# A change to a kernel

A Trainium2 kernel in raw Bass. Each change is traced through the code before it is run; then its result is given, and at the end why.

## The inputs

From the reference program:

~~~python
D_MODEL = 1024
BATCH = 1
SEQ = 128
DEPTH = 2
DEC_BATCH = 1
DEC_SEQ = 128
PAST_LEN = 128
GRID_W = 64
N_EVEN = (DEPTH + 1) // 2
N_ODD = DEPTH // 2
N_DIR = 2
HY_W = D_MODEL // 2
HY_ORDER = 2
HY_BANDS = 16
HY_EMB = 1 + 2 * HY_BANDS
HY_FF = 64
ML_W = D_MODEL // 2
ML_HEADS = 4
ML_HD = ML_W // ML_HEADS
ML_CHUNK = 64
EVEN_IN = 3 * HY_W + 4 * ML_W + N_DIR * 2 * ML_HEADS
ATT_HEADS = 16
ATT_HD = D_MODEL // ATT_HEADS
ATT_KV = 4
ATT_G = ATT_HEADS // ATT_KV
WINDOW = 128
QBLOCK = 128
ROPE_BASE = 10000.0
ODD_IN = (ATT_HEADS + 2 * ATT_KV) * ATT_HD
D_FF = 2816
N_EXPERTS = 8
TOP_K = 2
EPS = 1e-6
NEG = -1e30
kernel_name = "hyena_mlstm_swa_moe_diffusion_step"
~~~

The reference program's inputs, by name, type and shape:

~~~text
x_prompt: float32 [1, 128, 1024]
x_sample: float32 [1, 128, 1024]
state_C: float32 [1, 1, 2, 4, 128, 128]
state_n: float32 [1, 1, 2, 4, 128]
state_m: float32 [1, 1, 2, 4]
cache_k: float32 [1, 1, 4, 128, 64]
cache_v: float32 [1, 1, 4, 128, 64]
c: float32 [1, 1024]
c_ctx: float32 [1024]
norm1_g: float32 [2, 1024]
norm2_g: float32 [2, 1024]
w_ada: float32 [2, 1024, 6144]
b_ada: float32 [2, 6144]
ev_w_in: float32 [1, 1024, 3600]
ev_conv: float32 [1, 3, 1536]
hy_w1: float32 [1, 33, 64]
hy_b1: float32 [1, 64]
hy_w2: float32 [1, 64, 64]
hy_b2: float32 [1, 64]
hy_w3: float32 [1, 64, 2048]
hy_freq: float32 [1, 2, 64]
hy_d: float32 [1, 2, 512]
ml_b_gate: float32 [1, 2, 2, 4]
ml_norm_g: float32 [1, 4, 128]
ev_w_out: float32 [1, 1024, 1024]
ff_w1: float32 [1, 1024, 2816]
ff_w3: float32 [1, 1024, 2816]
ff_w2: float32 [1, 2816, 1024]
at_w_qkv: float32 [1, 1024, 1536]
at_q_g: float32 [1, 64]
at_k_g: float32 [1, 64]
at_sink: float32 [1, 16]
at_w_out: float32 [1, 1024, 1024]
moe_w_router: float32 [1, 1024, 8]
moe_b_router: float32 [1, 8]
moe_w1: float32 [1, 8, 1024, 2816]
moe_w3: float32 [1, 8, 1024, 2816]
moe_w2: float32 [1, 8, 2816, 1024]
~~~

## The kernel

This version passes the check below. Parts that the changes do not touch are left out, as marked.

~~~python
from contextlib import ExitStack
import concourse.bass as bass
import numpy as np
from concourse import mybir
ALU = mybir.AluOpType
ACT = mybir.ActivationFunctionType
F32 = mybir.dt.float32
F32R = mybir.dt.float32r
I32 = mybir.dt.int32
AX = mybir.AxisListType.X
P = 128
D = 1024
KD = D // P
G = 2
T = 128
# ... lines 16 to 20 left out
NE = 8
# ... lines 22 to 107 left out
def trunk(nc, a, o):
    with ExitStack() as ctx:
# ... lines 110 to 114 left out
        bank = [ctx.enter_context(nc.psum_tensor(f"bank{i}", [P, 512], F32)) for i in range(8)]
# ... lines 116 to 124 left out
        xr_hi = sb("xr_hi", [P, G, D], F32R)
# ... lines 126 to 145 left out
        msm = sb("msm", [P, 96])
        mlx = sb("mlx", [ROWS, 2])
        flag = sb("flag", [1, 1], I32)
# ... lines 149 to 151 left out
        Psel = sb("sel", [P, G, 2 * T], F32R)
# ... lines 153 to 162 left out
        xr_lo = sb("xr_lo", [P, G, D], F32R)
        x_hi2 = sb("x_hi2", [P, KD, T], F32R)
        hF = Gb[:, :, :].rearrange("p g n -> p (g n)").rearrange("p (k n) -> p k n", k=KD)
        def C(name, rows=P):
            at, n = CONST_COLS[name]
            return cst[0:rows, at:at + n]
        ident = C("ident")
# ... lines 170 to 242 left out
        dve = sem("dve_chain")
# ... lines 244 to 265 left out
        hT_a = sem("modulated_by_act")
        hT_d = sem("modulated_by_dve")
# ... lines 268 to 321 left out
        r_e = sem("router_exp")
        r_sel = sem("router_selected")
        r_pos = sem("router_positions")
        r_ok = sem("router_tables")
        hr_mm = sem("token_rows_turned")
        hr_t = sem("token_rows_high_taken")
        hr_l = sem("token_rows_low_taken")
# ... lines 329 to 344 left out
        h_g = sem("hidden_gated")
# ... lines 346 to 423 left out
        def high_of(eng, n):
# ... lines 425 to 430 left out
            nc.scalar.copy(w_hi[:, t % SPL, c], place[:, c]).then_inc(hi_ok, 1)
        def low_of(eng, n):
# ... lines 433 to 435 left out
            nc.vector.tensor_tensor(w_lo[:, t % SPL, c], raw_slot(n)[0][:, c], w_hi[:, t % SPL, c].bitcast(F32),
                                    ALU.subtract).then_inc(lo_ok, 1)
# ... lines 438 to 489 left out
        def _(sp):
# ... lines 491 to 521 left out
            def experts(r):
                f = experts_of(r)
                for n, (kind, t) in enumerate(order(f)):
                    e, c = t // NCH, t % NCH
                    if r == 0 and n < RAW:
                        tile_free(sp, MOE0 + n - RAW)
                    elif r == 0 and n < RAWX:
                        sp.wait_ge(used, sp_of(AOUT) + 1)
                        sp.wait_ge(stored_kv, 32)
                    else:
                        sp.wait_ge(lo_ok, n_split(f, n - RAWX))
                    load(f[2] + n, kind, c, lambda r, n: e1[e, :, r, n], lambda r, n: e3[e, :, r, n],
                         lambda i: e2[e, :, i, :])
            experts(0)
            sp.wait_ge(r_ok, 1)
# ... lines 537 to 543 left out
        def _(pool):
# ... lines 545 to 570 left out
            gp.dma_start(msm[:, 64:72], a["moe_b_router"].to_broadcast([P, NE])).then_inc(ld_r, 16)
            pool.wait_ge(x_l, 4)
            gp.dma_start(skip, a["hy_d"].rearrange("a o n -> a (o n)")).then_inc(ld_h2, 16)
            for w in range(3):
                if w:
                    pool.wait_ge(cv_ok, 2 * w)
                gp.dma_start(convw, a["ev_conv"][0][:, HW * w:HW * w + HW].rearrange("(a w) n -> a w n", a=1)
                             .to_broadcast([P, 3, HW])).then_inc(ld_cw, 16)
# ... lines 579 to 594 left out
            gp.dma_start(qkg[:, 0:64], a["at_q_g"].to_broadcast([P, AHD])).then_inc(ld_at, 16)
            gp.dma_start(qkg[:, 64:128], a["at_k_g"].to_broadcast([P, AHD])).then_inc(ld_at, 16)
            gp.dma_start(sinkb, a["at_sink"].to_broadcast([P, QH])).then_inc(ld_at, 16)
        @block.scalar
        def _(eng):
            sc = nc.scalar
            n_chain = [0]
            def link(ins):
                n_chain[0] += 1
                ins.then_inc(act, 1)
                eng.wait_ge(act, n_chain[0])
            eng.dma_start(crow[0:KD, :], a["c_ctx"].rearrange("(k p) -> k p", p=P)).then_inc(ld_c, 16)
            eng.dma_start(crow[KD:2 * KD, :], a["c"].rearrange("a (k p) -> (a k) p", p=P)).then_inc(ld_c, 16)
# ... lines 608 to 616 left out
            sc.copy(condz[:, :, 30:32], turned_c).then_inc(cond_s, 1)
            def high(n):
                high_of(eng, n)
            def stage_rows(p):
# ... lines 621 to 623 left out
                sc.copy(stage[:], bank[2][:, :]).then_inc(ada_stg, 1)
            n_warm = [0]
            def warm(fn):
                n_warm[0] += 1
                sc.activation(warmed[:, n_warm[0]:n_warm[0] + 1], C("one"), fn)
            def norm_root(i):
# ... lines 630 to 634 left out
                for g in range(G):
# ... lines 636 to 639 left out
                    c = slice(2 * i + g, 2 * i + g + 1)
                    link(sc.activation(xn[:, g, :], x[:, g, :], ACT.Square, accum_out=ssq[:, c]))
                    sc.activation(rt[:, c], ssq[:, c], ACT.Sqrt, bias=C("eps"), scale=1.0 / D).then_inc(n_rt, 1)
            def take_turned(s, norm):
                if norm is None:
                    for q in range(4):
                        g, h = q // 2, q % 2
                        eng.wait_ge(turned, 4 * s + q + 1)
                        sc.copy(x_hi[:, 4 * h:4 * h + 4, T * g:T * g + T],
                                bank[4 + q][:, :].rearrange("p (j n) -> p j n", j=4)).then_inc(x_h, 1)
                    return
                l, part = norm % 2, 3 * (norm // 2)
                eng.wait_ge(modc_ok, 1 if norm == 0 else 2)
                n = 2 * MODULATED.index(s)
                for h in range(2):
                    eng.wait_ge(turned, 4 * s + h + 1)
                    for j in range(4):
                        k = 4 * h + j
                        ins = sc.activation(hF[:, k, 0:T], bank[4 + h][:, P * j:P * j + P], ACT.Identity,
                                            bias=modc[:, l, part, k, 0:1], scale=sca[:, norm, k, 0:1])
                    ins.then_inc(hT_a, 1)
                    if s < 5:
                        k4 = slice(4 * h, 4 * h + 4)
                        eng.wait_ge(hT_a, n + h + 1)
                        sc.copy(x_hi[:, k4, 0:T], hF[:, k4, 0:T]).then_inc(x_h, 1)
                        eng.wait_ge(hT_d, n + h + 1)
                        sc.copy(x_hi[:, k4, T:2 * T], hF[:, k4, T:2 * T]).then_inc(x_h, 1)
            def gate_rows_out(s):
                for q in range(4):
                    eng.wait_ge(gbm, 4 * s + q + 1)
                    sc.copy(Gb[:, q // 2, 512 * (q % 2):512 * (q % 2) + 512], bank[4 + q][:, :]).then_inc(gbt, 1)
# ... lines 671 to 679 left out
            def hidden_high(f, c):
                for g in range(f[0]):
                    b, _, turn = unit_at(f, c, g)
                    eng.wait_ge(h_t, n_unit(f, c, g))
                    sc.copy(g_hi[:, b, :], turn[:, 0:TW]).then_inc(gh_ok, 1)
            def take_rows(f, t):
                eng.wait_ge(used, n_split(f, at_w(f, t)))
                sc.copy(y_hi[:, 0:512], bank[4][:, :])
                sc.copy(y_hi[:, 512:D], bank[5][:, :]).then_inc(y_a, 1)
# ... lines 689 to 705 left out
            def two_heads(dst, i):
                return lambda b: sc.copy(dst[:, 2 * i:2 * i + 2, :], b[:, :].rearrange("p (h n) -> p h n", h=2))
# ... lines 708 to 714 left out
            def block_of(dst, c0):
                return lambda g, b: sc.copy(dst[:, g, c0:c0 + 512], b[:, :])
# ... lines 717 to 719 left out
            def take_spectra(q):
                eng.wait_ge(f_spec, q + 1)
                sc.copy(spec[:, q // 3, q % 3, :], bank[4 + q % 2][:, :]).then_inc(f_spt, 1)
# ... lines 723 to 735 left out
            take_turned(0, 0)
            high(IN[1])
            take_proj(0, lambda b: sc.copy(gcol, b[0:16, 0:G * T]))
# ... lines 739 to 751 left out
            sc.activation(rowq[:, 8, :], rowq[:, 3, :], ACT.Ln, bias=C("one", ROWS)).then_inc(g_f, 1)
# ... lines 753 to 788 left out
            for d in range(NDIR):
                eng.wait_ge(cs_ok, d + 1)
                sc.copy(cout[:, d, :], bank[4 + d][:, :]).then_inc(cs_t, 1)
            sc.copy(sml[:, 240:248], bank[3][:, 288:296]).then_inc(cs_t, 1)
            eng.wait_ge(hs_q, 1)
            sc.activation(sml[:, 40:48], sml[:, 32:40], ACT.Sqrt, bias=C("eps"), scale=1.0 / HD).then_inc(hs_r, 1)
            eng.wait_ge(cs_t, 3)
            eng.dma_start(o["C"][0, 0].rearrange("d h i j -> i (d h) j"),
# ... lines 797 to 800 left out
            high(OUT[1])
            take_turned(1, None)
            high(OUT[2])
            gate_rows_out(0)
            high(OUT[3])
# ... lines 806 to 813 stand in the diff
                    gate_rows_out(1)
            high(QKV0)
            hidden_high(FFN0, NCH - 1)
# ... lines 817 to 824 stand in the diff
                    sc.activation(sqs[:, g, 512 * w:512 * w + n], b[:, 0:n], ACT.Square)
                    return sc.copy(qkv[:, g, 512 * w:512 * w + 512], b[:, :])
                return take
            def take_queries(w):
                for g in range(G):
                    eng.wait_ge(at_t, 3 + 2 * w + g + 1)
                    sc.copy(aqT[:, 4 * w:4 * w + 4, T * g:T * g + T],
                            bank[4 + 2 * g + w][:, :].rearrange("p (j n) -> p j n", j=4)).then_inc(at_ta, 1)
            stats = sml[:, 0:48].rearrange("p (g n) -> p g n", g=G)
            for b, w in enumerate(QKV_BLOCKS):
# ... lines 835 to 839 left out
                sc.activation(c, c, ACT.Sqrt, bias=C("eps"), scale=1.0 / AHD).then_inc(q_rt, 1)
# ... lines 841 to 851 left out
            for v in range(KV):
# ... lines 853 to 864 left out
                for q in range(3):
                    n = 3 * v + q
                    eng.wait_ge(pt_mm, n + 1)
                    if v >= 2 and q == 0:
                        eng.wait_ge(pv_mm, v - 1)
                    sc.copy(PTb[v % 2][:, 512 * q:512 * q + 512], bank[6 + n % 2][:, :]).then_inc(pt_t, 1)
            take_turned(4, None)
            for n in range(AOUT + 3, AOUT + 6):
# ... lines 873 to 884 stand in the diff
            def gathered(n, j, both):
                eng.wait_ge(gj_h, 4 * n + j + 1)
                got = bank[gather_banks(j, both)[0]][:, :].rearrange("p (k s t) -> p k s t", k=2, s=2)
                for i in range(2):
                    x_, _, at = own_input(NCH * (2 * n + i))
                    ins = sc.copy(x_[:, 2 * j:2 * j + 2, at:at + T], got[:, :, i, :])
                ins.then_inc(gx_h, 1)
            def experts(r):
                f = experts_of(r)
                if r:
                    for n in range(SPL):
                        ffn_high(f, n)
                for j in range(4):
                    gathered(PAIRS * r, j, True)
                for t in range(NCHE):
                    e, c = t // NCH, t % NCH
                    chunk(f, t)
                    if r == 0 and e == 0 and c in (1, 2):
                        for q in (2 * c - 2, 2 * c - 1):
                            eng.wait_ge(gbm, 12 + q + 1)
                            sc.copy(Gb[:, q // 2, 512 * (q % 2):512 * (q % 2) + 512], bank[2 + q % 2][:, :]
                                    ).then_inc(gbt, 1)
                    if c == 3:
                        eng.wait_ge(st_mm, NE * r + e + 1)
                        sc.copy(PselT[e % 2][:], bank[2][:, 0:G * T]).then_inc(st_t, 1)
                    if e % 2 and e < NE - 1 and 6 <= c < 10:
# ... lines 911 to 918 stand in the diff
            eng.wait_ge(fin, 1)
            for g, name in enumerate(("y_prompt", "y_sample")):
                eng.dma_start(o[name][0], x[:, g, :]).then_inc(stored, 16)
        @block.vector
        def _(eng):
            v_ = nc.vector
            n_chain = [0]
            def link(ins):
                n_chain[0] += 1
                ins.then_inc(dve, 1)
                eng.wait_ge(dve, n_chain[0])
            def bc(ap, n):
                return ap.unsqueeze(len(ap.shape)).to_broadcast([*ap.shape, n])
# ... lines 932 to 935 left out
            def range_reduce(n):
                s = sinb[0:64, :, :]
                link(v_.tensor_scalar(s[:, 1, :], s[:, 0, :], 1.0 / TWO_PI, RND, ALU.mult, ALU.add))
                link(v_.tensor_scalar(s[:, 1, :], s[:, 1, :], RND, None, ALU.subtract))
                c1 = float(np.float32(6.28125))
                c2 = float(np.float32(1.9350051879882812e-03))
                c3 = float(TWO_PI - 6.28125 - 1.9350051879882812e-03)
                link(v_.scalar_tensor_tensor(s[:, 2, :], s[:, 1, :], -c1, s[:, 0, :], ALU.mult, ALU.add))
                link(v_.scalar_tensor_tensor(s[:, 0, :], s[:, 1, :], -c2, s[:, 2, :], ALU.mult, ALU.add))
                link(v_.scalar_tensor_tensor(s[:, 2, :], s[:, 1, :], -c3, s[:, 0, :], ALU.mult, ALU.add))
                v_.tensor_scalar(s[:, 3, :], s[:, 2, :], -3.1415925, 3.1415925, ALU.max, ALU.min).then_inc(f_arg, 1)
            def filter_args(n):
                eng.wait_ge(f_mm, n + 1)
                link(v_.tensor_scalar(sinb[0:64, 0, :], bank[3][0:64, 256 + P * n:256 + P * n + P], hyp[:, 64 + n:65 + n],
                                      hyp[:, 66 + n:67 + n], ALU.add, ALU.mult))
                range_reduce(n)
            def normalised(r):
                eng.wait_ge(f_mm, 4 + r)
                scale, t0, t1 = mags[:, r, :], taps[:, 2 * r, :], taps[:, 2 * r + 1, :]
                link(v_.reciprocal(scale, bank[6 + r][:, :]))
                v_.tensor_tensor(t0, t0, scale, ALU.mult)
                link(v_.tensor_tensor(t1, t1, scale, ALU.mult))
                link(v_.tensor_tensor(t0[0:1], t0[0:1], skip[:, 512 * r:512 * r + 512], ALU.add))
                keep = C("keep")
                link(v_.scalar_tensor_tensor(scale, t1, keep[:, 0:1], t0, ALU.mult, ALU.add))
                v_.scalar_tensor_tensor(t1, t1, keep[:, 1:2], t0, ALU.mult, ALU.add).then_inc(f_nrm, 1)
            def magnitudes(r):
                eng.wait_ge(f_abs, r + 1)
                v_.tensor_tensor(mags[:, r, :], mags[:, r, :], magb[:, r, :], ALU.add).then_inc(f_sum, 1)
            def mod_columns(p, m0, m1):
# ... lines 966 to 970 left out
                return v_.tensor_tensor(kept, made[:, m0 - PHASES[p][0]:m1 - PHASES[p][0]], bc(bias, G), ALU.add)
            def mod_scales(l, i):
                return v_.scalar_tensor_tensor(sca[:, l + 2 * i], modc[:, l, 1 + 3 * i], 1.0,
                                               bc(ngc[:, l + 2 * i, :], G), ALU.add, ALU.mult)
            def norm_rows(i):
                for g in range(G):
                    c = slice(2 * i + g, 2 * i + g + 1)
                    eng.wait_ge(n_rt, 2 * i + g + 1)
                    link(v_.reciprocal(rstd[:, c], rt[:, c]))
                    v_.tensor_scalar(xn[:, g, :], x[:, g, :], rstd[:, c], None, ALU.mult).then_inc(rows_ok, 1)
            def take_turned(s, norm):
                if norm is None:
                    for q in range(4):
                        g, h = q // 2, q % 2
                        part = slice(4 * h, 4 * h + 4), slice(T * g, T * g + T)
                        eng.wait_ge(x_h, inputs_split(s) - 3 + q)
                        v_.tensor_tensor(x_lo[:, part[0], part[1]], bank[4 + q][:, :].rearrange("p (j n) -> p j n", j=4),
                                         x_hi[:, part[0], part[1]].bitcast(F32), ALU.subtract).then_inc(x_l, 1)
                    return
                l, part = norm % 2, 3 * (norm // 2)
                for h in range(2):
                    eng.wait_ge(turned, 4 * s + 2 + h + 1)
                    if h == 0:
                        eng.wait_ge(modc_ok, 1 if norm == 0 else 2)
                    for j in range(4):
                        k = 4 * h + j
                        ins = v_.tensor_scalar(hF[:, k, T:2 * T], bank[6 + h][:, P * j:P * j + P],
                                               sca[:, norm, k, 1:2], modc[:, l, part, k, 1:2], ALU.mult, ALU.add)
                    ins.then_inc(hT_d, 1)
                    if s < 5:
                        k4 = slice(4 * h, 4 * h + 4)
                        for g in range(G):
                            c = slice(T * g, T * g + T)
                            eng.wait_ge(x_h, inputs_split(s) - 3 + 2 * h + g)
                            v_.tensor_tensor(x_lo[:, k4, c], hF[:, k4, c], x_hi[:, k4, c].bitcast(F32), ALU.subtract
                                             ).then_inc(x_l, 1)
                if s < 5:
                    eng.wait_ge(x_l, inputs_split(s))
            def gate_source(s):
                l, part = s // 2, 2 + 3 * (s % 2)
                for g in range(G):
                    ins = v_.tensor_copy(Gb[:, g, :].rearrange("p (k n) -> p k n", k=KD),
                                         bc(modc[:, l, part, :, g], P))
                ins.then_inc(gbs, 1)
            def add_projection(n0, s):
# ... lines 1016 to 1021 left out
                for i in range(4):
                    n, g, c = n0 + i, i % 2, slice(512 * (i // 2), 512 * (i // 2) + 512)
                    eng.wait_ge(used, sp_of(out[2 * (i // 2)]) + 2)
                    link(v_.tensor_tensor(tmpr[:, g, :], out_bank(n)[:, :], Gb[:, g, c], ALU.mult))
                    v_.tensor_tensor(x[:, g, c], x[:, g, c], tmpr[:, g, :], ALU.add).then_inc(ro_t, 1)
# ... lines 1027 to 1036 left out
            take_turned(0, 0)
# ... lines 1038 to 1042 left out
            v_.tensor_copy(selq, bc(C("quad", ROWS), P)).then_inc(sel_ok, 1)
# ... lines 1044 to 1056 left out
            v_.tensor_scalar(rowq[:, 0, :], bank[3][0:ROWS, 256:256 + P], gb[:, 0:1], None, ALU.add)
            v_.tensor_scalar(rowq[:, 1, :], bank[3][0:ROWS, 256 + P:256 + 2 * P], gb[:, 1:2], None, ALU.add).then_inc(g_in, 1)
# ... lines 1059 to 1061 left out
            link(v_.scalar_tensor_tensor(rowq[:, 2, :], rowq[:, 1, :], 0.0, rowq[:, 8, :], ALU.min, ALU.subtract))
            fwd, bwd = slice(0, 8), slice(32, 40)
            v_.tensor_tensor_scan(rowq[fwd, 4, :], ones[fwd, :], rowq[fwd, 2, :], 0.0, ALU.mult, ALU.add)
            link(v_.tensor_tensor_scan(rowq[bwd, 4, ::-1], ones[bwd, :], rowq[bwd, 2, ::-1], 0.0, ALU.mult, ALU.add))
            link(v_.tensor_tensor(rowq[:, 5, :], rowq[:, 0, :], rowq[:, 4, :], ALU.subtract))
# ... lines 1067 to 1069 left out
            link(v_.tensor_tensor(rowq[:, 7, :], rowq[:, 4, :], rowq[:, 6, :], ALU.add))
# ... lines 1071 to 1074 left out
            v_.scalar_tensor_tensor(rowh.rearrange("p (h n) -> p h n", h=NH),
                                    rowq[:, 6, :].unsqueeze(1).to_broadcast([ROWS, NH, P]), -1.0,
                                    bc(C("head", ROWS), P), ALU.mult, ALU.mult).then_inc(g_mu, 1)
# ... lines 1078 to 1086 left out
            v_.tensor_copy(ident_r[:], ident)
            v_.tensor_copy(mask_r[:].rearrange("p d n -> p (d n)"), C("mask")).then_inc(mk_ok, 1)
# ... lines 1089 to 1101 left out
            def conv_sum(c):
# ... lines 1103 to 1105 left out
                v_.tensor_tensor(uc, uc, bank[4 + c % 2][:, :], ALU.add).then_inc(cv_ok, 1)
# ... lines 1107 to 1135 left out
            def fft_product(n):
# ... lines 1137 to 1144 left out
                link(v_.tensor_tensor(re, re, ztmp, ALU.subtract))
                v_.tensor_tensor(im, bank[6][:, :], B, ALU.mult)
                link(v_.tensor_tensor(ztmp, bank[7][:, :], Dd, ALU.mult))
                link(v_.tensor_tensor(im, im, ztmp, ALU.add))
                eng.sem_inc(fz_ok, 1)
# ... lines 1150 to 1165 left out
            link(v_.tensor_tensor(den[:, :, 4:8], pden[:, :, 4:8], tiny, ALU.add))
            eng.sem_inc(den_t, 1)
            link(v_.scalar_tensor_tensor(low_den, den, -1.0, floor, ALU.mult, ALU.max))
            link(v_.tensor_tensor(den, den, low_den, ALU.max))
            link(v_.reciprocal(rden, den))
# ... lines 1171 to 1173 left out
            def head_rows(q):
# ... lines 1175 to 1181 left out
                if g:
                    link(v_.tensor_tensor(T0, heads(bank[d][:, :]), bc(w_inter, HD), ALU.mult))
                    link(v_.tensor_tensor(T0, T0, num, ALU.add))
                    link(v_.tensor_tensor(dst, T0, bc(rd, HD), ALU.mult))
                else:
                    link(v_.tensor_tensor(dst, num, bc(rd, HD), ALU.mult))
                eng.sem_inc(nu_t, 1)
                if d:
                    link(v_.tensor_tensor(hs, hs, T1, ALU.add))
# ... lines 1191 to 1198 left out
            for d in range(NDIR):
                ins = v_.scalar_tensor_tensor(kw[:, d], heads(bank[0][:, :]), HD ** -0.5,
                                              bc(cols[:, 3, 32 * d:32 * d + 4], HD), ALU.mult, ALU.mult)
# ... lines 1202 to 1206 left out
            v_.tensor_reduce(sml[:, 32:40], sq.rearrange("p g (h n) -> p (g h) n", h=NH), AX, ALU.add
# ... lines 1208 to 1212 left out
            link(v_.tensor_tensor(sigo, sigo, mgain.unsqueeze(1).to_broadcast([P, G, HW]), ALU.mult))
            link(v_.tensor_tensor(hall, hall, sigo, ALU.mult))
            eng.wait_ge(hs_r, 1)
            link(v_.reciprocal(sml[:, 48:56], sml[:, 40:48]))
            for g in range(G):
                hg = heads(xn[:, g, HW:2 * HW])
                link(v_.tensor_tensor(hg, hg, bc(sml[:, 48 + 4 * g:52 + 4 * g], HD), ALU.mult))
            hyena_gate(3)
            eng.wait_ge(iz_ok, 4)
            for g in range(G):
                eng.sem_inc(rows_ok, 1)
            low(OUT[0])
            take_turned(1, None)
# ... lines 1226 to 1244 left out
            def hidden_low(f, c):
                for g in range(f[0]):
                    b, _, turn = unit_at(f, c, g)
                    eng.wait_ge(gh_ok, n_unit(f, c, g))
                    v_.tensor_tensor(g_lo[:, b, :], turn[:, 0:TW], g_hi[:, b, :].bitcast(F32), ALU.subtract
                                     ).then_inc(gl_ok, 1)
            def take_rows(f, t):
                eng.wait_ge(y_a, (f[1] - G * NCH + t) // NCH + 1)
                for h in range(2):
                    c = slice(512 * h, 512 * h + 512)
                    ins = v_.tensor_tensor(y_lo[:, c], bank[4 + h][:, :], y_hi[:, c].bitcast(F32), ALU.subtract)
                ins.then_inc(y_d, 1)
            def chunk(f, c):
# ... lines 1258 to 1263 left out
                gated(f, c)
                if 0 < c < f[3] - 1:
                    ffn_low(f, 3 * c + 3)
                if f is not FFN0 and c and c % NCH == 0:
                    take_rows(f, c - 1)
# ... lines 1269 to 1276 stand in the diff
            low(QKV0)
            hidden_low(FFN0, NCH - 1)
            eng.wait_ge(gbt, 8)
            for q in range(4):
                if q == 0:
                    eng.wait_ge(ff_g0, 1)
                if q == 2:
                    eng.wait_ge(used, sp_of(QKV0))
                g, c = q // 2, slice(512 * (q % 2), 512 * (q % 2) + 512)
                link(v_.tensor_tensor(tmpf[:, q % 2, :], bank[4 + q][:, :], Gb[:, g, c], ALU.mult))
                link(v_.tensor_tensor(x[:, g, c], x[:, g, c], tmpf[:, q % 2, :], ALU.add))
# ... lines 1288 to 1295 stand in the diff
            for b, w in enumerate(QKV_BLOCKS):
                nh = 8 if w < 2 else KV
                c = slice(8 * w, 8 * w + nh)
                if b < 2:
                    low(QKV0 + 3 + 2 * b)
# ... lines 1301 to 1303 left out
                for g in range(G):
                    ins = v_.tensor_reduce(stats[:, g, c],
                                           sqs[:, g, 512 * w:512 * w + AHD * nh].rearrange("p (h n) -> p h n", n=AHD),
                                           AX, ALU.add)
# ... lines 1308 to 1311 left out
                link(v_.reciprocal(stats[:, :, c], stats[:, :, c]))
                for g in range(G):
                    qk = qkv[:, g, 512 * w:512 * w + AHD * nh].rearrange("p (h n) -> p h n", n=AHD)
                    link(v_.tensor_tensor(qk, qk, bc(stats[:, g, c], AHD), ALU.mult))
                    gain = qkg[:, 0:64] if w < 2 else qkg[:, 64:128]
                    link(v_.tensor_tensor(qk, qk, gain.unsqueeze(1).to_broadcast([P, nh, AHD]), ALU.mult))
                half = qkv[:, 1, 512 * w:512 * w + AHD * nh].rearrange("p (h a b n) -> p h a b n", a=2, b=2, n=16)
                a1, a2 = half[:, :, :, 0, :], half[:, :, :, 1, :]
                cos, sin = (C(n).rearrange("p (a n) -> p a n", a=2).unsqueeze(1).to_broadcast([P, nh, 2, 16])
# ... lines 1321 to 1326 left out
                v_.tensor_tensor(a1, tt[0], tt[1], ALU.subtract)
                link(v_.tensor_tensor(a2, tt[2], tt[3], ALU.add))
                eng.sem_inc(q_ok, 1)
# ... lines 1330 to 1334 left out
                if b == 1:
                    for q in range(3):
                        eng.wait_ge(at_t, q + 1)
                        for odd in range(2):
                            part = slice(64 * odd, 64 * odd + 64)
# ... lines 1340 to 1343 left out
            def maxima(v):
# ... lines 1345 to 1347 left out
                for part in range(3):
                    ins = v_.tensor_reduce(mx[:, 4 * part:4 * part + 4],
                                           bank[b + part][:, :].rearrange("p (h n) -> p h n", h=4), AX, ALU.max)
                link(ins)
                link(v_.tensor_tensor(mx[:, 4:8], mx[:, 4:8], mx[:, 8:12], ALU.max))
                s4 = sinkb[:, 4 * v:4 * v + 4].unsqueeze(1).to_broadcast([P, 2, 4])
# ... lines 1354 to 1357 left out
                link(v_.tensor_tensor(sml[:, 176 + 8 * v:184 + 8 * v].rearrange("p (g h) -> p g h", g=2),
                                      neg.rearrange("p (g h) -> p g h", g=2), s4, ALU.add))
                eng.sem_inc(sc_m, 1)
            def values(v):
# ... lines 1362 to 1364 left out
                link(v_.tensor_tensor(sk, sk, sums[:, 0:8], ALU.add))
                link(v_.tensor_tensor(sk[:, 4:8], sk[:, 4:8], sums[:, 8:12], ALU.add))
                link(v_.reciprocal(sk, sk))
                eng.wait_ge(pv_mm, v + 1)
                for g in range(G):
                    ins = v_.tensor_tensor(xn[:, g, TW * v:TW * v + TW].rearrange("p (h n) -> p h n", h=4),
                                           bank[b][:, TW * g:TW * g + TW].rearrange("p (h n) -> p h n", h=4),
                                           bc(sk[:, 4 * g:4 * g + 4], AHD), ALU.mult)
# ... lines 1373 to 1378 left out
                if v < 3:
                    low(AOUT + v)
            eng.wait_ge(pv_t, KV)
            for g in range(G):
                eng.sem_inc(rows_ok, 1)
# ... lines 1384 to 1391 stand in the diff
            top, dsum = rw[:, 64:66], rw[:, 66:68]
            gates = rw[:, 68:88].rearrange("p (g e) -> p g e", g=G)
            place = rw[:, 88:108].rearrange("p (g e) -> p g e", g=G)
            cnt = rw[:, 108:110]
            cmp1 = rw[:, 128:256].rearrange("p (g i j) -> p g i j", g=G, i=NE)
# ... lines 1397 to 1435 stand in the diff
                        ins = v_.tensor_scalar(Psel[:, g, T * i:T * i + T], C("iota")[:, P * r:P * r + P],
                                               place[:, g, e + i + 1:e + i + 2], None, ALU.is_equal)
                ins.then_inc(p_ok, 1)
            def gathered(n, j, both):
                eng.wait_ge(gj_l, 4 * n + j + 1)
# ... lines 1441 to 1445 left out
            def combined(n, r, e, h):
                for i in range(2):
                    c = slice(512 * i, 512 * i + 512)
                    eng.wait_ge(cb, 4 * n + 2 * h + i + 1)
                    if r == 0 and e == 0:
                        ins = v_.tensor_scalar(acc[:, h, c], bank[2 + i][:, :], gates[:, h, e + 1:e + 2], None, ALU.mult)
                    else:
                        ins = v_.scalar_tensor_tensor(acc[:, h, c], bank[2 + i][:, :], gates[:, h, e + 1:e + 2],
                                                      acc[:, h, c], ALU.mult, ALU.add)
                    ins.then_inc(cb_t, 1)
            def experts(r):
                f = experts_of(r)
# ... lines 1458 to 1469 stand in the diff
                    chunk(f, t)
                    if e and c in (1, 2):
                        combined(NE * r + e - 1, r, e - 1, c - 1)
                    if e % 2 and e < NE - 1:
                        if c == 4:
                            eng.wait_ge(st_mm, NE * r + e + 1)
                            selector(r, e + 1)
                        if 6 <= c < 10:
                            gathered(PAIRS * r + e // 2 + 1, c - 6, False)
                hidden_low(f, NCHE - 1)
                take_rows(f, NCHE - 1)
                for h in range(G):
                    combined(NE * r + NE - 1, r, NE - 1, h)
            experts(0)
            crowded = eng.value_load(flag[0:1, 0:1], min_val=0, max_val=1)
            with eng.If(crowded > 0):
                experts(1)
            eng.wait_ge(gbt, 16)
            eng.wait_ge(cb_t, 4 * NE)
            for q in range(4):
                g, c = q // 2, slice(512 * (q % 2), 512 * (q % 2) + 512)
                link(v_.tensor_tensor(acc[:, g, c], acc[:, g, c], Gb[:, g, c], ALU.mult))
                link(v_.tensor_tensor(x[:, g, c], x[:, g, c], acc[:, g, c], ALU.add))
            eng.sem_inc(fin, 1)
        @block.tensor
        def _(eng):
            pe = nc.tensor
            def mm(out, lhsT, rhs, start, stop):
                return pe.matmul(out, lhsT, rhs, start=start, stop=stop)
# ... lines 1499 to 1523 left out
            def ada_cols(p):
                eng.wait_ge(ada_stg, p + 1)
                n = 2 * (PHASES[p][1] - PHASES[p][0])
                for j in range(4):
                    c = PHASE_COLS[p] + n * j
                    ins = mm(bank[3][:, c:c + n], stage[:, P * j:P * j + P], C("pair")[:, 0:n], True, True)
                ins.then_inc(ada_col, 1)
            def turn_rows(s):
                for q in range(4):
# ... lines 1533 to 1535 left out
                    for j in range(4):
                        c = 512 * half + P * j
                        ins = pe.transpose(bank[4 + q][:, P * j:P * j + P], xn[:, g, c:c + P], ident)
# ... lines 1539 to 1542 left out
            def proj(t, n, width):
# ... lines 1544 to 1547 left out
                if width is None:
                    w_h, w_l = split_tile(n, KD)
                    for h in range(2):
                        c = slice(P * h, P * h + P)
                        for k in range(KD):
                            ins = split3(b[:, TW * h:TW * h + TW], x_hi[:, k, :], x_lo[:, k, :], w_h[:, k, c],
                                         w_l[:, k, c], False, k == 0, k == KD - 1)
                else:
                    w_h, w_l = (t_[:, sp_of(n) % SPL, 0:KD * width].rearrange("p (k n) -> p k n", k=KD) for t_ in (w_hi, w_lo))
                    for k in range(KD):
                        if k == HALFK:
                            wait_inputs(0, 1)
                        ins = split3(b[0:width, 0:G * T], x_hi[:, k, :], x_lo[:, k, :], w_h[:, k, :], w_l[:, k, :],
                                     False, k == 0, k == KD - 1)
                ins.then_inc(used, 1)
            def pair_half(s, n, i, banks, ready):
# ... lines 1564 to 1566 left out
                for g in range(G):
                    if i == 0:
                        ready(g)
                    for kk in range(HALFK):
                        k, c = HALFK * i + kk, slice(T * g, T * g + T)
                        ins = split3(banks[g][:, :], x_hi[:, k, c], x_lo[:, k, c], w_h[:, kk, :], w_l[:, kk, :],
                                     True, k == 0, k == KD - 1)
# ... lines 1574 to 1581 left out
            def spectra(q):
# ... lines 1583 to 1587 left out
                mm(bank[4 + q % 2][:, :], C(("fc", "fs0", "fd")[k]), both, True, True).then_inc(f_spec, 1)
            def conv(c):
                eng.wait_ge(cw_ok, c + 1)
                for i in range(2):
                    ins = mm(bank[4 + c % 2][:, :], C("shift")[:, P * i:P * i + P], hyT0[:, 2 * (c % 2) + i, :],
                             i == 0, i == 1)
                ins.then_inc(cv_mm, 1)
            def weight_logs(q):
                out = bank[4 + q % 2][:, :]
                mm(out, selq[:, q, :], rowh, True, False)
                masked = mask_r[:, q // 2, :].unsqueeze(1).to_broadcast([P, NH, P])
# ... lines 1599 to 1601 left out
            pe.transpose(bank[3][:, 0:G * KD], crow, ident[0:G * KD, 0:G * KD]).then_inc(cond_m, 1)
# ... lines 1603 to 1606 left out
            pe.transpose(bank[0][:, 3 * P:4 * P], ada_rows, ident).then_inc(ac_mm, 1)
# ... lines 1608 to 1630 left out
            for f in range(2):
                for g in range(G):
                    c = ROWS * (G * f + g)
                    ins = mm(bank[3][0:ROWS, 256 + P * f:256 + P * f + P], C("spread", 16)[:, c:c + ROWS],
# ... lines 1635 to 1654 left out
            for i, r in enumerate((5, 9, 10, 11)):
                ins = mm(bank[3][:, 256 + 64 * i:256 + 64 * i + ROWS], rowq[:, r, :], ident[0:ROWS, 0:ROWS], True, True)
# ... lines 1657 to 1703 left out
            def fft(n):
# ... lines 1705 to 1708 left out
                mm(bank[7][:, :], C("fsn"), u[:, g, 0:HW], True, True).then_inc(fz_mm, 1)
            def inverse_fft(n):
                eng.wait_ge(fz_ok, n + 1)
                mm(bank[6][:, :], C("ic"), zre[n % 2], True, False)
                mm(bank[6][:, :], C("is"), zim[n % 2], False, True).then_inc(iz_mm, 1)
# ... lines 1714 to 1745 left out
            for h in range(NH):
                ins = pe.transpose(bank[0][:, P * h:P * h + P], kT[:, h, 0:T], ident)
# ... lines 1748 to 1776 left out
            def gate_rows(s):
                eng.wait_ge(gbs, s + 1)
                for q in range(4):
                    for j in range(4):
                        c = 512 * (q % 2) + P * j
                        ins = mm(bank[4 + q][:, P * j:P * j + P], Gb[:, q // 2, c:c + P], ident, True, True)
# ... lines 1783 to 1799 left out
            def wide(f, c, i):
# ... lines 1801 to 1806 left out
                for g in range(f[0]):
# ... lines 1808 to 1811 left out
                    for kk in range(HALFK):
# ... lines 1813 to 1816 left out
                        ins = mm(up[:, :], xl, hi[:, kk, :], False, k == KD - 1)
                ins.then_inc(used, 1)
            def turn_hidden(f, c):
                for g in range(f[0]):
                    b, _, turn = unit_at(f, c, g)
                    eng.wait_ge(h_g, n_unit(f, c, g))
                    for j in range(2):
                        ins = pe.transpose(turn[:, P * j:P * j + P], grow[b][:, P * j:P * j + P], ident)
                    ins.then_inc(h_t, 1)
            def down(f, c):
# ... lines 1827 to 1830 left out
                for g in range(f[0]):
                    b, _, _ = unit_at(f, c, g)
                    eng.wait_ge(gl_ok, n_unit(f, c, g))
                    for j in range(2):
                        gh, gl = (t[:, b, P * j:P * j + P] for t in (g_hi, g_lo))
                        first, last = c % NCH == 0 and j == 0, c % NCH == NCH - 1 and j == 1
                        outs = [(bank[4 + 2 * g + h][:, :], slice(512 * h, 512 * h + 512)) for h in range(2)]
# ... lines 1838 to 1862 left out
            for b in range(3):
# ... lines 1864 to 1866 left out
                if b == 1:
# ... lines 1868 to 1870 left out
                    for q in range(3):
                        for v in range(KV):
                            src = (kd[:, q, v] if q < 2 else ckd[:, v]).rearrange("p d n -> p (d n)")
                            ins = pe.transpose(bank[3 + 2 * q][:, P * v:P * v + P], src, ident)
                        ins.then_inc(at_t, 1)
            def turn_queries(w):
                eng.wait_ge(q_ok, w + 2)
                for g in range(G):
                    for j in range(4):
                        c = 512 * w + P * j
                        ins = pe.transpose(bank[4 + 2 * g + w][:, P * j:P * j + P], qkv[:, g, c:c + P], ident)
# ... lines 1882 to 1901 left out
            for v in range(KV):
# ... lines 1903 to 1906 left out
                for q in range(3):
# ... lines 1908 to 1910 left out
                    for j in range(4):
                        i = 4 * q + j
                        ins = pe.transpose(bank[6 + n % 2][:, P * j:P * j + P], Pb[v % 2][:, P * i:P * i + P], ident)
                    ins.then_inc(pt_mm, 1)
                eng.wait_ge(pt_t, 3 * v + 3)
                for h in range(4):
                    own = slice(1280 + AHD * v, 1280 + AHD * v + AHD)
# ... lines 1918 to 1920 left out
                    mm(out, PT[1], cv[:, AHD * v:AHD * v + AHD], True, False)
                    ins = mm(out, PT[2], qkv[:, 1, own], False, True)
                ins.then_inc(pv_mm, 1)
            turn_rows(4)
# ... lines 1925 to 1944 stand in the diff
            mm(bank[1][:, 0:8], C("prefix"), sel[:, 0, :], True, True)
            mm(bank[1][:, 8:16], C("prefix"), sel[:, 1, :], True, False)
            mm(bank[1][:, 8:16], ones[:, :], sel[:, 0, :], False, True)
            mm(bank[1][:, 16:24], ones[:, :], sel[:, 0, :], True, False)
            mm(bank[1][:, 16:24], ones[:, :], sel[:, 1, :], False, True).then_inc(r_pos, 1)
            def gather(n, j, both):
                eng.wait_ge(p_ok, n + 1)
                for rows, b, done in zip((xr_hi, xr_lo), gather_banks(j, both), (gj_h, gj_l)):
# ... lines 1953 to 1958 left out
            def combine(n, e, h):
# ... lines 1960 to 1964 left out
                    eng.wait_ge(cb_t, 4 * n + 2)
                for i in range(2):
                    sel_, c = PselT[e % 2][:, T * h:T * h + T], slice(512 * i, 512 * i + 512)
                    mm(bank[2 + i][:, :], sel_, y_hi[:, c], True, False)
                    mm(bank[2 + i][:, :], sel_, y_lo[:, c], False, True).then_inc(cb, 1)
# ... lines 1970 to 1975 stand in the diff
                    gather(PAIRS * r, j, True)
                for t in range(NCHE):
                    e, c = t // NCH, t % NCH
                    n = NE * r + e
                    if c == 0 and e % 2 == 0:
# ... lines 1981 to 1991 left out
                    if c in (1, 2):
                        if e:
                            combine(n - 1, e - 1, c - 1)
                        elif r == 0:
# ... lines 1996 to 1998 left out
                            for q in (2 * c - 2, 2 * c - 1):
                                for j in range(4):
                                    at = 512 * (q % 2) + P * j
                                    ins = mm(bank[2 + q % 2][:, P * j:P * j + P], Gb[:, q // 2, at:at + P], ident,
                                             True, True)
                                ins.then_inc(gbm, 1)
                    if c == 3:
# ... lines 2006 to 2010 left out
                        for g in range(G):
                            ins = pe.transpose(bank[2][:, T * g:T * g + T],
                                               Psel[:, g, T * (e % 2):T * (e % 2) + T].bitcast(F32), ident)
                        ins.then_inc(st_mm, 1)
                    if e % 2 and e < NE - 1 and 6 <= c < 10:
# ... lines 2016 to 2018 left out
                            eng.wait_ge(gx_h, 4 * (n // 2 + 1) + c - 6)
                            eng.wait_ge(gx_l, 4 * (n // 2 + 1) + c - 6)
                        gather(n // 2 + 1, c - 6, False)
                turn_hidden(f, NCHE - 1)
# ... lines 2023 to 2032 stand in the diff
_INS = ["x_prompt", "x_sample", "state_C", "state_n", "state_m", "cache_k", "cache_v", "c", "c_ctx",
        "norm1_g", "norm2_g", "w_ada", "b_ada", "ev_w_in", "ev_conv", "hy_w1", "hy_b1", "hy_w2", "hy_b2", "hy_w3",
        "hy_freq", "hy_d", "ml_b_gate", "ml_norm_g", "ev_w_out", "ff_w1", "ff_w3", "ff_w2", "at_w_qkv", "at_q_g",
        "at_k_g", "at_sink", "at_w_out", "moe_w_router", "moe_b_router", "moe_w1", "moe_w3", "moe_w2"]
_OUTS = [("y_prompt", (1, T, D)), ("y_sample", (1, T, D)), ("C", (1, 1, NDIR, NH, HD, HD)), ("n", (1, 1, NDIR, NH, HD)),
# ... lines 2038 to 2042 left out
    arrays, ins, outs = {}, {}, {}
# ... lines 2044 to 2046 left out
        ins[name] = nc.dram_tensor(f"in_{name}", arr.shape, mybir.dt.from_np(arr.dtype), kind="ExternalInput").ap()
# ... lines 2048 to 2052 left out
~~~

## The check

Each version is built for the chip and then run in the instruction-level simulator with its race detector on. The run must end, and the outputs must be finite and agree with the reference within bounds. A version can fail by a data race, a semaphore race, a deadlock, NaN or inf, wrong values, a read of memory that it has not written, or a refusal by the build. The simulator fills memory that was never written with NaN and refuses most reads of bytes that still belong to an earlier tile.

## Change 1, to the kernel above

~~~diff
--- before.py
+++ after.py
@@ -806,8 +806,8 @@
             high(FF0)
             high(FF0 + 1)
             norm_root(1)
+            take_turned(2, 2)
             high(FF0 + 2)
-            take_turned(2, 2)
             for c in range(NCH):
                 chunk(FFN0, c)
                 if c == 0:
@@ -817,8 +817,8 @@
             high(QKV0 + 1)
             eng.wait_ge(stored_st, STATE_STORES)
             norm_root(2)
+            take_turned(3, 1)
             high(QKV0 + 2)
-            take_turned(3, 1)
             def take_qkv(w):
                 def take(g, b):
                     n = 512 if w < 2 else 256
@@ -873,12 +873,13 @@
                 high(n)
             eng.wait_ge(stored_kv, 32)
             norm_root(3)
+            take_turned(5, 3)
             high(MOE0 + 2)
-            take_turned(5, 3)
             warm(ACT.Exp)
             for q in range(4):
+                h, g = q // 2, q % 2
                 eng.wait_ge(hr_mm, q + 1)
-                sc.copy(xr_hi[:, q // 2, 512 * (q % 2):512 * (q % 2) + 512], bank[4 + q][:, :]).then_inc(hr_t, 1)
+                sc.copy(xr_hi[:, g, 512 * h:512 * h + 512], bank[6 - 2 * h + g][:, :]).then_inc(hr_t, 1)
             eng.wait_ge(r_l, 1)
             sc.activation(rw[:, 16:32], rw[:, 16:32], ACT.Exp).then_inc(r_e, 1)
             warm(ACT.Silu)
@@ -911,8 +912,8 @@
                         gathered(PAIRS * r + e // 2 + 1, c - 6, False)
                 hidden_high(f, NCHE - 1)
                 take_rows(f, NCHE - 1)
+            experts(0)
             eng.wait_ge(r_ok, 1)
-            experts(0)
             crowded = eng.value_load(flag[0:1, 0:1], min_val=0, max_val=1)
             with eng.If(crowded > 0):
                 experts(1)
@@ -1269,8 +1270,8 @@
                 if c < f[3] - 1:
                     ffn_low(f, 3 * c + 4)
             norm_rows(1)
+            take_turned(2, 2)
             low(FF0 + 2)
-            take_turned(2, 2)
             gate_source(1)
             for c in range(NCH):
                 chunk(FFN0, c)
@@ -1288,8 +1289,8 @@
                 if q % 2:
                     eng.sem_inc(resid, 1)
             norm_rows(2)
+            take_turned(3, 1)
             low(QKV0 + 1)
-            take_turned(3, 1)
             low(QKV0 + 2)
             gate_source(2)
             stats = sml[:, 0:48].rearrange("p (g n) -> p g n", g=G)
@@ -1384,8 +1385,8 @@
             take_turned(4, None)
             add_projection(4, 2)
             norm_rows(3)
+            take_turned(5, 3)
             low(MOE0 + 2)
-            take_turned(5, 3)
             L, E = rw[:, 0:16].rearrange("p (g e) -> p g e", g=G), rw[:, 16:32].rearrange("p (g e) -> p g e", g=G)
             sel = rw[:, 32:48].rearrange("p (g e) -> p g e", g=G)
             rank = rw[:, 48:64].rearrange("p (g e) -> p g e", g=G)
@@ -1397,39 +1398,43 @@
             cmp2 = rw[:, 256:384].rearrange("p (g i j) -> p g i j", g=G, i=NE)
             eng.wait_ge(ld_r, 32)
             eng.wait_ge(r_mm, 1)
-            link(v_.tensor_tensor(L, bank[0][:, 0:16].rearrange("p (g e) -> p g e", g=G),
-                                  msm[:, 64:72].unsqueeze(1).to_broadcast([P, G, NE]), ALU.add))
+            for g in range(G):
+                ins = v_.tensor_tensor(L[:, g, :], bank[3 * g][:, 0:NE], msm[:, 64:72], ALU.add)
+            link(ins)
             link(v_.tensor_reduce(top, L, AX, ALU.max))
             v_.tensor_tensor(E, L, bc(top, NE), ALU.subtract).then_inc(r_l, 1)
-            for g in range(G):
-                Li = L[:, g, :].unsqueeze(2).to_broadcast([P, NE, NE])
-                Lj = L[:, g, :].unsqueeze(1).to_broadcast([P, NE, NE])
-                v_.tensor_tensor(cmp1[:, g], Lj, Li, ALU.is_gt)
-                link(v_.tensor_tensor(cmp2[:, g], Lj, Li, ALU.is_equal))
-                link(v_.tensor_tensor(cmp2[:, g], cmp2[:, g], C("tri").rearrange("p (i j) -> p i j", i=NE), ALU.mult))
-                link(v_.tensor_tensor(cmp1[:, g], cmp1[:, g], cmp2[:, g], ALU.add))
+            Li = L.unsqueeze(3).to_broadcast([P, G, NE, NE])
+            Lj = L.unsqueeze(2).to_broadcast([P, G, NE, NE])
+            lower = C("tri").rearrange("p (i j) -> p i j", i=NE).unsqueeze(1).to_broadcast([P, G, NE, NE])
+            v_.tensor_tensor(cmp1, Lj, Li, ALU.is_gt)
+            link(v_.tensor_tensor(cmp2, Lj, Li, ALU.is_equal))
+            link(v_.tensor_tensor(cmp2, cmp2, lower, ALU.mult))
+            link(v_.tensor_tensor(cmp1, cmp1, cmp2, ALU.add))
             link(v_.tensor_reduce(rank, cmp1, AX, ALU.add))
             link(v_.tensor_scalar(sel, rank, 1.5, None, ALU.is_lt))
             v_.memset(gates, 0.0)
             link(v_.memset(place, -1.0))
             eng.sem_inc(r_sel, 1)
-            for q in range(4):
-                c = slice(512 * (q % 2), 512 * (q % 2) + 512)
-                eng.wait_ge(hr_t, q + 1)
-                v_.tensor_tensor(xr_lo[:, q // 2, c], bank[4 + q][:, :], xr_hi[:, q // 2, c].bitcast(F32),
-                                 ALU.subtract).then_inc(hr_l, 1)
-            eng.wait_ge(r_e, 1)
-            link(v_.tensor_tensor(E, E, sel, ALU.mult))
-            link(v_.tensor_reduce(dsum, E, AX, ALU.add))
-            link(v_.reciprocal(dsum, dsum))
-            link(v_.tensor_tensor(gates[:, :, 1:9], E, bc(dsum, NE), ALU.mult))
+            def rows_low(h):
+                c = slice(512 * h, 512 * h + 512)
+                for g in range(G):
+                    eng.wait_ge(hr_t, 2 * h + g + 1)
+                    v_.tensor_tensor(xr_lo[:, g, c], bank[6 - 2 * h + g][:, :], xr_hi[:, g, c].bitcast(F32),
+                                     ALU.subtract).then_inc(hr_l, 1)
+            def router_gates():
+                eng.wait_ge(r_e, 1)
+                link(v_.tensor_tensor(E, E, sel, ALU.mult))
+                link(v_.tensor_reduce(dsum, E, AX, ALU.add))
+                link(v_.reciprocal(dsum, dsum))
+                link(v_.tensor_tensor(gates[:, :, 1:9], E, bc(dsum, NE), ALU.mult))
+                link(v_.tensor_scalar(cnt[:, 1:2], cnt[:, 0:1], float(P) + 0.5, None, ALU.is_gt))
+                link(v_.tensor_copy(flag[0:1, 0:1], cnt[0:1, 1:2]))
+                eng.sem_inc(r_ok, 1)
+            rows_low(0)
             eng.wait_ge(r_pos, 1)
+            v_.tensor_reduce(cnt[:, 0:1], bank[1][:, 16:24], AX, ALU.max)
             link(v_.tensor_tensor(place[:, :, 1:9], bank[1][:, 0:16].rearrange("p (g e) -> p g e", g=G), sel, ALU.mult))
             link(v_.tensor_scalar(place[:, :, 1:9], place[:, :, 1:9], 1.0, None, ALU.subtract))
-            link(v_.tensor_reduce(cnt[:, 0:1], bank[1][:, 16:24], AX, ALU.max))
-            link(v_.tensor_scalar(cnt[:, 1:2], cnt[:, 0:1], float(P) + 0.5, None, ALU.is_gt))
-            link(v_.tensor_copy(flag[0:1, 0:1], cnt[0:1, 1:2]))
-            eng.sem_inc(r_ok, 1)
             def selector(r, e):
                 for i in range(2):
                     for g in range(G):
@@ -1458,12 +1463,15 @@
                 if r:
                     eng.wait_ge(st_mm, NE * r)
                 selector(r, 0)
+                if r == 0:
+                    rows_low(1)
                 if r:
                     for n in range(SPL):
                         ffn_low(f, n)
                 for j in range(4):
                     gathered(PAIRS * r, j, True)
                 if r == 0:
+                    router_gates()
                     gate_source(3)
                 for t in range(NCHE):
                     e, c = t // NCH, t % NCH
@@ -1925,20 +1933,21 @@
             eng.wait_ge(pv_t, 4)
             out_proj(4, range(AOUT, AOUT + 4))
             turn_rows(5)
-            eng.wait_ge(hT_a, 8)
-            eng.wait_ge(hT_d, 8)
             eng.wait_ge(ro_t, 8)
             eng.wait_ge(ld_r, 32)
-            for g in range(G):
-                for k in range(KD):
-                    ins = mm(bank[0][:, NE * g:NE * g + NE], hF[:, k, T * g:T * g + T], msm[:, NE * k:NE * k + NE],
-                             k == 0, k == KD - 1)
+            for h in range(2):
+                eng.wait_ge(hT_a, 7 + h)
+                eng.wait_ge(hT_d, 7 + h)
+                for g in range(G):
+                    for k in range(4 * h, 4 * h + 4):
+                        ins = mm(bank[3 * g][:, 0:NE], hF[:, k, T * g:T * g + T], msm[:, NE * k:NE * k + NE],
+                                 k == 0, k == KD - 1)
             ins.then_inc(r_mm, 1)
             for q in range(4):
-                g = q // 2
+                h, g = q // 2, q % 2
                 for j in range(4):
-                    k = 4 * (q % 2) + j
-                    ins = pe.transpose(bank[4 + q][:, P * j:P * j + P], hF[:, k, T * g:T * g + T], ident)
+                    k = 4 * h + j
+                    ins = pe.transpose(bank[6 - 2 * h + g][:, P * j:P * j + P], hF[:, k, T * g:T * g + T], ident)
                 ins.then_inc(hr_mm, 1)
             eng.wait_ge(r_sel, 1)
             sel = rw[:, 32:48].rearrange("p (g e) -> p g e", g=G)
@@ -1970,6 +1979,9 @@
             def experts(r):
                 f = experts_of(r)
                 for j in range(4):
+                    if r == 0 and j % 2 == 0:
+                        eng.wait_ge(hr_t, j + 2)
+                        eng.wait_ge(hr_l, j + 2)
                     if j >= 2:
                         eng.wait_ge(gx_h, 4 * PAIRS * r + j - 1)
                         eng.wait_ge(gx_l, 4 * PAIRS * r + j - 1)
@@ -2023,10 +2035,8 @@
                 down(f, NCHE - 1)
                 for h in range(G):
                     combine(NE * r + NE - 1, NE - 1, h)
-            eng.wait_ge(hr_t, 4)
-            eng.wait_ge(hr_l, 4)
+            experts(0)
             eng.wait_ge(r_ok, 1)
-            experts(0)
             crowded = eng.value_load(flag[0:1, 0:1], min_val=0, max_val=1)
             with eng.If(crowded > 0):
                 experts(1)
~~~

### Trace

1. Hunks in order.
- ACT, norms 1, 2, 3: `take_turned(2,2)`, `(3,1)`, `(5,3)` move ahead of one `high(...)`. x_hi, hF, turned, x_h, hT_a, hi_ok.
- ACT, row copies: q now means `h, g = q // 2, q % 2`; banks 6, 7, 4, 5; writes xr_hi.
- ACT: `r_ok` wait moves behind `experts(0)`.
- DVE: the same three `take_turned` moves, ahead of `low(...)`.
- DVE router: L from banks 0 and 3; comparisons over both g at once; `rows_low(h)`; `router_gates()`; cnt reduced earlier; r_ok raised later.
- DVE experts: `rows_low(1)` after the first selector, `router_gates()` after four `gathered`.
- PE: router matmuls in two k halves into `bank[3 * g]`; transposes to `bank[6 - 2 * h + g]`.
- PE experts: hr_t/hr_l waits at j = 0 and 2; the three waits before `experts(0)` go, with r_ok afterwards.

2. Could the moved `take_turned` deadlock? For s=2, ACT waits `turned` (PE), `modc_ok`, and `hT_d`, which DVE raises in its own `take_turned(2, 2)`. DVE waits `turned`, `x_h` and finally its own `x_l`. PE's `turn_rows` needs rows_ok, raised by DVE in `norm_rows(1)`, before the moved call. Nothing in this ring names FF0+2's split. The later high/low keep their order in the hi_ok and lo_ok counts. The same ring serves s=3: DVE's `norm_rows(2)` precedes it, and the residual loop before waits only `used, sp_of(QKV0)`, tiles ahead of QKV0. For s=5 the split block is skipped by `if s < 5`. No cycle appears.

3. Does the earlier write hit live x_hi or hF (which is Gb)? ACT still waits `turned` before every hF write. DVE's last Gb reads (`link(... Gb[:, g, c] ...)`) precede rows_ok, which precedes turned. gate_source(1) still follows DVE's take_turned, whose x_h waits cover ACT's hF reads. Ordering is retained.

4. PE router. hT_a gets 2 per modulated norm, s = 0, 2, 3, 5, so s=5 takes it to 7 at h=0 and 8 at h=1; hT_d likewise. At `wait_ge(hT_a, 7)` and `wait_ge(hT_d, 7)`, k 0..3 of both T halves are in hF, and the h=0 pass reads exactly `range(0, 4)`. At 8, k 4..7 are in. The increment sits on the fourth instruction of each half; ScalarE and VectorE are strict FIFO, and each value has a single incrementing engine. Reads are covered.

5. Do the split accumulations destroy one another? Order: bank 0 k0..3, bank 3 k0..3, bank 0 k4..7, bank 3 k4..7. start is at k==0 only. Both groups are open at once, and the Trainium skill's PSUM page says a starting matmul clears the written bits over its whole 2 KiB bank in the quadrants it writes, so these two groups, both starting and both on all 128 partitions, would fail in one bank. Here they lie in different banks, so each k4 adds to its own sum. r_mm is raised on the last matmul, and matmuls complete in program order, so bank 0 is complete too.

6. Is bank 3 free? The latest earlier users are attention and the out projection. PE has waited `pv_t, 4` and now `ro_t, 8` before the first router matmul; the eighth ro_t follows the linked multiplication reading the last out_bank. The next PE matmuls after the router wait `r_sel`, raised after DVE's linked read of L. Bank 3 is closed on both sides.

7. Row transposes. q=0: h0 g0 bank 6; q=1: h0 g1 bank 7; q=2: h1 g0 bank 4; q=3: h1 g1 bank 5. ACT copies the same bank to `xr_hi[:, g, 512h:]`; DVE rows_low(0) waits hr_t 1, 2 and reads 6, 7; rows_low(1) waits 3, 4 and reads 4, 5. k = 4h+j matches column 512h+128j. Turned data in banks 4..7 was fully read by hT_a 8 and hT_d 8, before the transposes. ACT and DVE never share a bank unordered, thanks to hr_t. Mapping agrees.

8. Router vector operations. L is [P,2,8]; `L.unsqueeze(3)` and `unsqueeze(2)` broadcast to [P,2,8,8], three free dimensions. The tensor_tensor layout is three 3-D patterns beyond the channel count; the rope products in this kernel already have shape [P, nh, 2, 16]. `Lj > Li` keeps i as the third axis and reduces j, as before. `lower` repeats tri over g, a stride-0 dimension. Each bank read has one PSUM input plus msm in SBUF. cmp1's unlinked write is followed by two linked operations before it is read. These are legal and equivalent.

9. Late gates and flag. cnt[:,0:1] comes from bank 1 after `r_pos, 1`, with linked operations behind it before use. gates are zeroed before r_sel and filled in router_gates, ahead of the first `combined`. r_e needs r_l, then an ACT Exp issued before ACT's `experts(0)`; no cycle. r_ok follows the linked flag copy, and ACT, PE and SP wait for r_ok before their value_load. Bank 1's readers used to be ordered by r_ok: now the reduce and the linked place multiplication precede selector, whose p_ok gates PE's first gather.

10. Can the experts start without all rows? PE j=0 waits hr_t 2, hr_l 2; rows_low(0) precedes selector. DVE's rows_low(1) needs only hr_mm 3 and 4, issued by PE before r_sel. PE j=2 waits 4 and 4, supplied without PE's help. `got` has k=2 per j, so j=0,1 take columns 0..511 and j=2,3 take 512..1023; the halves match the waits, though the gather's operand lines are left out.

11. Which banks do gathers 0 and 1 write? Banks 4 and 5 may still hold h=1 rows there, since only count 2 has been awaited. The body of `gather_banks` is left out. `if j >= 2` with `j - 1` implies two alternating pairs. The rows for h=0 going to 6 and 7 first agrees with a pair there that is needed early; 4 and 5 being one of the two pairs would be a race. No printed line decides it.

12. gate_source(3) overwrites Gb, hence hF. DVE has passed `hr_t` 4 in rows_low(1), which means PE's four groups of transposes, and the router matmuls ahead of them, are complete. That question closes.

13. Weighing: waits, counts, mappings and shapes hold. The riskiest new access is the first pair of gathers writing PSUM while rows_low(1) or ACT's q=2,3 copies read banks 4 and 5; `eng.wait_ge(hr_t, j + 2)` closes it for banks 6 and 7, while the bank choice itself is unseen. No failure is shown on the printed lines, so a pass is expected, with a data race as the alternative.

Verdict before the run: it passes the check (chance of passing: 77 in 100).

### Result

The version passed the check. It also gave the right result on a Trainium2 chip.

## Why change 1 passed

A near version failed with a data race:

~~~text
PsumBankConflict: PSUM bank conflict (core 0): PE WRITE(bank1) and the earlier DVE READ(bank1) both use PSUM bank 1, partitions 0-31, and nothing orders them: the earlier instruction is DVE instruction #479 and engine PE is only synchronized with DVE instructions through #474.
Prior Instruction I-6317 : DVE TensorReduce wait:S[dve_chain]>=165 out=[dt.float32@arena_set+12396:[[16896, 128], [1, 1]]] in=[dt.float32@bank1_set+16:[[512, 128], [1, 8]]] op=AluOpType.max axis=AxisListType.X  update:S[dve_chain]++1
[cut]
~~~

From that version to this one:

~~~diff
--- before.py
+++ after.py
@@ -1428,5 +1428,4 @@
                 link(v_.reciprocal(dsum, dsum))
                 link(v_.tensor_tensor(gates[:, :, 1:9], E, bc(dsum, NE), ALU.mult))
-                link(v_.tensor_reduce(cnt[:, 0:1], bank[1][:, 16:24], AX, ALU.max))
                 link(v_.tensor_scalar(cnt[:, 1:2], cnt[:, 0:1], float(P) + 0.5, None, ALU.is_gt))
                 link(v_.tensor_copy(flag[0:1, 0:1], cnt[0:1, 1:2]))
@@ -1434,4 +1433,5 @@
             rows_low(0)
             eng.wait_ge(r_pos, 1)
+            v_.tensor_reduce(cnt[:, 0:1], bank[1][:, 16:24], AX, ALU.max)
             link(v_.tensor_tensor(place[:, :, 1:9], bank[1][:, 0:16].rearrange("p (g e) -> p g e", g=G), sel, ALU.mult))
             link(v_.tensor_scalar(place[:, :, 1:9], place[:, :, 1:9], 1.0, None, ALU.subtract))
~~~

The easiest place to break was the read of `bank[1][:, 16:24]`. The kernel before the change raised r_ok after that reduce, and PE had `eng.wait_ge(r_ok, 1)` before `experts(0)`; that protected it. The change moves the wait behind `experts(0)`, so the reduce needs another order.

Here the reduce stands right after `eng.wait_ge(r_pos, 1)`, ahead of the place multiplication and `selector(r, 0)`. VectorE is strict FIFO (skill page), and `ins.then_inc(p_ok, 1)` comes from a later DVE instruction. PE's `gather` opens with `eng.wait_ge(p_ok, n + 1)`, so no expert write to bank 1 can precede the read.

The near version kept the reduce in `router_gates`, after the four `gathered`. Its message names a DVE TensorReduce on `bank1_set+16`, eight elements, as instruction #479, with PE synchronized only through #474. In `router_gates` four DVE instructions precede that reduce, so #474 is likely the last one of `gathered`. The message, cut as shown, does not print the PE instruction; likely it is an expert matmul.

The deciding rule is the message's: two engines on one PSUM bank and partitions need an order. The PSUM page agrees, and says such a collision raises an error on the chip. The near version on a chip: not run.

The trace in hindsight. Step 9 decided it: the reduce and the place multiplication "precede selector, whose p_ok gates PE's first gather", the point the near version breaks.

Step 2 is false: the residual loop "waits only `used, sp_of(QKV0)`"; it also has `eng.wait_ge(ff_g0, 1)` at q == 0. The no-cycle result stands.

Step 13 is false that `eng.wait_ge(hr_t, j + 2)` "closes it for banks 6 and 7": that orders ACT's copies, while DVE's reads there need hr_l or p_ok.

Step 10 is false that rows_low(1) "needs only hr_mm 3 and 4": it waits hr_t 3 and 4, which ACT's copies raise after hr_mm, and on DVE it stands behind `eng.wait_ge(r_pos, 1)`. PE's part in all of these comes before `experts(0)`, so no cycle follows.

Step 11 guessed about `gather_banks`, whose body is left out. The pass shows no conflict in the simulator; the bank choice stays unseen. Step 6's out_bank and step 9's SP value_load also rest on left-out lines.

To carry over. When a wait before a phase is moved behind it, list every read of a PSUM bank the old wait covered, and check that each is issued before an increment the bank's next writer still awaits, and that this increment sits on the read or a later compute instruction of its engine, or comes behind a wait or an explicit drain that covers the read.
